# A change to a kernel

A Trainium2 kernel in raw Bass. Each change is traced through the code before it is run; then its result is given, and at the end why.

## The inputs

From the reference program:

~~~python
D_MODEL = 1024
BATCH = 1
SEQ = 512
DEPTH = 2
N_MIXERS = 2
HEAD_DIM = 64
N_HEADS = D_MODEL // HEAD_DIM
N_KV_HEADS = N_HEADS // 4
GROUP = N_HEADS // N_KV_HEADS
Q_DIM = N_HEADS * HEAD_DIM
KV_DIM = N_KV_HEADS * HEAD_DIM
QKV_DIM = Q_DIM + 2 * KV_DIM
WINDOW = 128
BLOCK = 128
ROT_DIM = HEAD_DIM // 4
ROPE_THETA = 500000.0
CONV_CH = D_MODEL
CONV_WIDTH = 31
D_FF = 2816
FFN_RES_WEIGHT = 0.5
NORM_EPS = 1e-6
LN_EPS = 1e-5
N_ATTN_LAYERS = (DEPTH + 1) // 2
N_CONV_LAYERS = DEPTH // 2
kernel_name = "hybrid_swa_sink_conformer_conv_macaron"
_drawn_inputs = setup_inputs
def setup_inputs(seed: int = 0) -> dict:
    key = jax.random.key(seed)
    ks = jax.random.split(key, 20)
    def nrm(k, shape, scale):
        return jax.random.normal(k, shape, jnp.float32) * scale
    na, nc = N_ATTN_LAYERS, N_CONV_LAYERS
    return {
        "x": nrm(ks[0], (BATCH, SEQ, D_MODEL), 1.0),
        "norm_pre": 1.0 + nrm(ks[1], (DEPTH, 3, D_MODEL), 0.05),
        "norm_post": 1.0 + nrm(ks[2], (DEPTH, 3, D_MODEL), 0.05),
        "w_ffn_in": nrm(ks[3], (DEPTH, 2, D_MODEL, 2 * D_FF), D_MODEL ** -0.5),
        "w_ffn_out": nrm(ks[4], (DEPTH, 2, D_FF, D_MODEL), D_FF ** -0.5),
        "attn_w_qkv": nrm(ks[5], (na, D_MODEL, QKV_DIM), D_MODEL ** -0.5),
        "attn_b_qkv": nrm(ks[6], (na, QKV_DIM), 0.02),
        "attn_w_o": nrm(ks[7], (na, Q_DIM, D_MODEL), Q_DIM ** -0.5),
        "attn_b_o": nrm(ks[8], (na, D_MODEL), 0.02),
        "attn_sinks": nrm(ks[9], (na, N_HEADS), 0.5),
        "conv_w_pw1": nrm(ks[10], (nc, D_MODEL, 2 * CONV_CH), D_MODEL ** -0.5),
        "conv_b_pw1": nrm(ks[11], (nc, 2 * CONV_CH), 0.02),
        "conv_w_dw": nrm(ks[12], (nc, CONV_WIDTH, CONV_CH), CONV_WIDTH ** -0.5),
        "conv_b_dw": nrm(ks[13], (nc, CONV_CH), 0.02),
        "conv_ln_g": 1.0 + nrm(ks[14], (nc, CONV_CH), 0.05),
        "conv_ln_b": nrm(ks[15], (nc, CONV_CH), 0.02),
        "conv_w_pw2": nrm(ks[16], (nc, CONV_CH, D_MODEL), CONV_CH ** -0.5),
        "conv_b_pw2": nrm(ks[17], (nc, D_MODEL), 0.02),
    }
def setup_inputs(seed=0):
    import zlib
    import numpy as np
    out = dict(_drawn_inputs(seed))
    spreads = {}
    factors = {'attn_sinks': 3.917, 'conv_b_pw1': 4.851, 'conv_ln_b': 5.182, 'conv_b_pw2': 3.273}
    for name, (base, spread) in spreads.items():
        noise = np.random.default_rng([zlib.crc32(name.encode()), seed]).standard_normal(out[name].shape)
        drawn = base * np.exp(spread * noise) if base else spread * noise
        out[name] = __import__('jax').numpy.asarray(drawn.astype(out[name].dtype))
    for name, factor in factors.items():
        out[name] = (out[name] * factor).astype(out[name].dtype)
    return out
~~~

## The kernel

This version passes the check below. Parts that the changes do not touch are left out, as marked.

~~~python
from contextlib import ExitStack
import numpy as np
import concourse.bass as bass
from concourse import mybir
F32 = mybir.dt.float32
F32R = mybir.dt.float32r
BF16 = mybir.dt.bfloat16
ALU = mybir.AluOpType
ACT = mybir.ActivationFunctionType
AX = mybir.AxisListType
P = 128
D = 1024
T = 512
KD = D // P
# ... lines 15 to 17 left out
HEADS, KV, HD = 16, 4, 64
GROUP = HEADS // KV
ROT, THETA = HD // 4, 500000.0
NB = T // P
CW = 31
RING = 4
# ... lines 24 to 30 stand in the diff
HALF = P // 2
PAIRS = GROUPS // 2
# ... lines 33 to 41 stand in the diff
QKV_SLOTS, DOWN_SLOTS, PW1_SLOTS = 12, KD, 2 * KD
FFN0 = 0
QKV = FFN0 + FFN_SLOTS
WO = QKV + QKV_SLOTS
FFN1 = WO + DOWN_SLOTS
FFN2 = FFN1 + FFN_SLOTS
PW1 = FFN2 + FFN_SLOTS
PW2 = PW1 + PW1_SLOTS
# ... lines 50 to 61 left out
def build_program(nc, stream, xT, cols_in, rope_c, rope_s, ident_in, ident_b_in, mask_in, mats_in, conv_in,
                  u_dram, z_dram, outT):
    ctx = ExitStack()
    with ctx:
        def sb(name, shape, dt=F32):
            return ctx.enter_context(nc.sbuf_tensor(name, shape, dt))
        def sem(name):
            return ctx.enter_context(nc.semaphore(name))
# ... lines 70 to 76 left out
        G, U = sb("gate_tmp", [P, 2, T]), sb("up_tmp", [P, 2, T])
        ss = sb("sum_sq", [P, T])
        sq = sb("sq_tmp", [P, 2, T])
        r_pre = sb("r_pre", [P, T])
        cols = sb("cols", [P, N_COLS])
        rc, rs = sb("rope_cos", [P, T]), sb("rope_sin", [P, T])
        ident = sb("ident", [P, P])
        ident_b, mask = sb("ident_b", [P, P], BF16), sb("mask", [P, 2, 2 * P], BF16)
        ones = sb("ones", [P, 1])
        eps, tiny = sb("eps", [P, 2]), sb("tiny", [P, 2])
        qT = sb("qT", [P, KD, T])
        kT = sb("kT", [P, 2, T])
        V = sb("V", [P, NB, KV * HD])
        r_col, root_col = sb("r_col", [P, NB]), sb("root_col", [P, NB])
        mx, neg_m, neg_sinks = sb("mx", [P, 2, 4]), sb("neg_m", [P, 2, 4]), sb("neg_sinks", [P, HEADS])
        sink_in, sink_e = sb("sink_in", [P, 2, 4]), sb("sink_e", [P, 2, 4])
        row_sum, den = sb("row_sum", [P, 2, 4]), sb("den", [P, 2, 4])
        fv = f[:, :, :].rearrange("p a n -> p (a n)")
        prob = [fv[:, i * 1024:(i + 1) * 1024].rearrange("p (j k) -> p j k", j=4) for i in range(2)]
        probT = [fv[:, 2048 + i * 1024:2048 + (i + 1) * 1024].rearrange("p (kb c) -> p kb c", kb=2)
                 for i in range(2)]
        probT_halves = [fv[:, 2048 + i * 1024:2048 + (i + 1) * 1024].rearrange("p (b r q) -> p r b q", r=2, q=HALF)
                        for i in range(2)]
# ... lines 100 to 106 stand in the diff
        w_nat = [[conv_c[:, at + c * CW + i:at + c * CW + i + 1] for i in range(CW)] for c in range(NAT)]
# ... lines 108 to 139 stand in the diff
        WO_BANKS = 4, 5
        A_LAST, B_LAST, BCAST_LAST = (6, 7, 0), (1, 2, 3), bank[0]
        OUT_BANKS = 6, 7, 1, 2
        PE_OUT, PE_FULL = len(OUT_BANKS), 2
        gains = [G[:, :, :].rearrange("p a n -> p (a n)")[:, k * P:(k + 1) * P] for k in range(PE_OUT)]
        last_sq = sq[:, 1, :], sq[:, 0, :], U[:, 0, :]
# ... lines 146 to 154 left out
        s_ones, s_zeros = sem("ones_written"), sem("zeros_written")
# ... lines 156 to 162 left out
        s_evac = sem("slot_evacuated")
# ... lines 164 to 168 left out
        s_stat, s_root, s_diag = sem("sum_sq_done"), sem("root_done"), sem("rms_inverted")
        s_bc, s_rpre = sem("rms_broadcast"), sem("r_pre_ready")
# ... lines 171 to 173 left out
        s_swap = [sem(f"qk_swapped{i}") for i in range(10)]
        s_vs, s_v = sem("v_scaled"), sem("v_ready")
        s_qk, s_m, s_exp, s_p = sem("scores_ready"), sem("max_ready"), sem("exp_done"), sem("probs_ready")
        s_t, s_tb = sem("probs_transposed"), sem("probT_copied")
        s_pv, s_ohi, s_o = sem("pv_done"), sem("o_hi_ready"), sem("o_ready")
# ... lines 179 to 192 stand in the diff
        s_dl, s_var = sem("rest_mean_ready"), sem("var_ready")
        s_lroot, s_linv, s_lbc = sem("std_ready"), sem("std_inverted"), sem("mean_and_std_broadcast")
        s_z, s_zact, s_zhi, s_zlo = sem("z_normalised"), sem("z_activated"), sem("z_hi_ready"), sem("z_lo_ready")
        s_out = sem("out_stored")
        s_gain, s_fn = sem("gains_ready"), sem("f_normalised")
        s_sum, s_final = sem("residual_summed"), sem("output_ready")
        HALVES = slice(0, T // 2), slice(T // 2, T)
        def by_phase(v):
            return v.rearrange("p (q n) -> p q n", q=PH)
        def by_token(v):
            return v.rearrange("p (n q) -> p q n", q=PH)
# ... lines 204 to 209 left out
        def _(sp):
            PRE = SUBS * KD
            sp.dma_start(cols[:, 0:PRE], cols_in[:, 0:PRE]).then_inc(s_pre, 16)
            for k in range(KD):
                at = slice(k * P, (k + 1) * P)
                sp.dma_start(h[:, k, :], xT[at, :]).then_inc(s_h0[k], 16)
                sp.dma_start(first_raw[:, :, at], stream[0:RING, :, at].rearrange("s p n -> p s n")
                             ).then_inc(s_raw0[k], 16)
                if k == 2:
                    sp.dma_start(cols[:, PRE:], cols_in[:, PRE:]).then_inc(s_cols, 16)
            for s in range(RING):
                sp.dma_start(raw[:, s, :], stream[RING + s, :, :]).then_inc(s_raw[s], 16)
            def load(n, s):
                sp.wait_ge(s_lo, n + (1 - RING))
                sp.dma_start(raw[:, s, :], stream[bass.ds(n, 1), :, :].rearrange("a p n -> p (a n)")
                             ).then_inc(s_raw[s], 16)
            def loads(turn0, turn1):
                with sp.Fori(turn0, turn1) as i:
                    for s in range(RING):
                        load(RING * i + s, s)
            def by_groups(dram, j):
                return dram[j, :, :].rearrange("(g c) (q n) -> (c q) g n", g=GROUPS, q=PH)
            def load_matrices(i):
                for k in range(MATS + PAIRS * (i - 1) if i else 0, min(MATS + PAIRS * i, PAIRS * CONVS)):
                    if i:
                        sp.wait_ge(s_cv, k - MATS + 1)
                    sp.dma_start(mats[k % MATS], mats_in[k // PAIRS, k % PAIRS, :, :]).then_inc(s_mats[k % MATS], 16)
            def store_u(i):
                sp.wait_ge(s_u, NAT + i + 1)
# ... lines 239 to 247 stand in the diff
            def load_y(i):
                sp.wait_ge(s_zd[i % 4], 16 * (i // 4 + 1))
                sp.dma_start(y[:, NAT + i, :], z_dram[i, :, :]).then_inc(s_y[NAT + i], 16)
            conv_turn = (PW1 + 2 * RING) // RING
            loads(2, conv_turn)
# ... lines 253 to 260 stand in the diff
                    load_matrices(0)
# ... lines 262 to 278 stand in the diff
                sp.dma_start(outT[m * P:(m + 1) * P, tok], h[:, m, tok]).then_inc(s_out, 16)
            for m in range(PE_FULL, KD):
                store(s_ha, PE_FULL, m, HALVES[0])
            for m in range(PE_OUT, KD):
                store(s_h, PE_OUT, m, HALVES[1])
            sp.wait_ge(s_out, 16 * (KD - PE_FULL + KD - PE_OUT + PE_OUT))
        @block.gpsimd
        def _(pool):
            pool.wait_ge(s_h0[KD - 1], 16)
            for dst, src in ((ident_b, ident_b_in), (ident, ident_in), (rc, rope_c), (rs, rope_s)):
                pool.dma_start(dst[:, :], src[:, :]).then_inc(s_const, 16)
# ... lines 290 to 297 left out
            nc.gpsimd.memset(spare, 0.0).then_inc(s_zeros, 1)
            pool.wait_ge(s_mm, QKV)
            nc.gpsimd.memset(a_lo[:, :, :].bitcast(F32), 0.0).then_inc(s_zeros, 1)
            pool.wait_ge(s_zeros, 2)
# ... lines 302 to 304 left out
            for t in range(NB):
                if t % 2:
                    pool.wait_ge(s_evac, QKV + 11 + t // 2)
                else:
                    pool.wait_ge(s_vs, t // 2 + 1)
# ... lines 310 to 316 stand in the diff
        CONSTS = 6 * 16
        @block.tensor
        def _(pe):
            def mm3(out, lw, lx, first, last):
                nc.tensor.matmul(out, lw[0], lx[0], start=first, stop=False)
# ... lines 322 to 326 left out
            def keep_warm(count, out=7):
                for _ in range(count):
                    nc.tensor.matmul(bank[out][:, :], ident_b[:, :], mask[:, :, :], start=True, stop=True)
            def add_columns(src, first, last, blocks=range(NB)):
                for t in blocks:
                    for part in range(2):
                        to = slice(part * HALF, (part + 1) * HALF)
                        ins = nc.tensor.matmul(STAT[to, t:t + 1], src[:, t * P + part * HALF:t * P + (part + 1) * HALF],
                                               ones[:, 0:1], start=(first and t == blocks[0]), stop=last,
                                               skip_group_check=True)
                return ins
            def broadcast(out=BCAST, blocks=range(NB)):
                for t in blocks:
                    ins = nc.tensor.matmul(out[:, t * P:(t + 1) * P], r_col[:, t:t + 1].broadcast_to([P, P]),
# ... lines 341 to 368 left out
            def four_slots(n0, x, out, hi_ready, lo_ready):
                for k in range(KD - 2):
                    pe.wait_ge(*hi_ready(k))
                    for s in range(RING):
                        if k == 0:
                            pe.wait_ge(s_lo, n0 + s + 1)
                            pe.wait_ge(s_evac, n0 + s - RING + 1)
# ... lines 376 to 386 left out
            def first_four(n0, sub):
# ... lines 388 to 390 left out
                def upper(k, tok):
                    for s in range(RING):
# ... lines 393 to 397 left out
                        for part in range(2):
                            nc.tensor.matmul(bank[FIRST_BANKS[s]][:, tok], w[KD * s + k][part], x_hi[:, k, tok],
                                             start=(k == 0 and tok == A and part == 0), stop=False,
                                             skip_group_check=True)
# ... lines 402 to 449 left out
            def body(n, s):
                pe.wait_ge(s_lo, n + 1)
                pe.wait_ge(s_evac, n + (1 - RING))
                for k in range(KD):
                    last = x_block(s, k)
                last.then_inc(s_mm, 1)
# ... lines 456 to 548 left out
            def output():
                A, B = HALVES
                sub, done = SUBS - 1, [0, 0]
                def residual(k, tok):
                    nc.tensor.matmul(bank[OUT_BANKS[k]][:, tok], ident[:, :], h[:, k, tok], start=True, stop=False,
                                     skip_group_check=True)
                def gained(k, half):
# ... lines 556 to 559 left out
                    nc.tensor.matmul(bank[OUT_BANKS[k]][:, tok], gains[k], f[:, k, tok], start=False, stop=True,
                                     skip_group_check=True).then_inc(s_sum, 1)
# ... lines 562 to 638 left out
            def attention():
                def transposes(t):
# ... lines 641 to 643 left out
                    for kb in range(0 if t >= NB else 1, 2):
                        for j in range(4):
                            for rows in range(2):
                                at, c = slice(rows * HALF, (rows + 1) * HALF), 4 * kb + j
# ... lines 648 to 650 left out
                def values(t):
# ... lines 652 to 654 left out
                    if t < 2:
                        pe.wait_ge(s_evac, QKV + 10 + t + 1)
# ... lines 657 to 694 left out
                values(steps - 1)
                out_product(4, KD)
                for m in range(2, KD - 2):
                    down_slot(WO + m, m % RING)
                last_two(WO, 1)
# ... lines 700 to 714 stand in the diff
                        for m in range(SHIFTS):
                            for odd, rows, out in ((0, 0, 0), (0, 1, 1), (1, 0, 1), (1, 1, 0)):
                                at, to = slice(rows * HALF, (rows + 1) * HALF), slice(out * HALF, (out + 1) * HALF)
# ... lines 718 to 782 stand in the diff
                                           v[:, :], start=True, stop=True)
# ... lines 784 to 791 stand in the diff
                broadcast_phases(bank[6], dl).then_inc(s_lbc, 1)
                pe.wait_ge(s_linv, 1)
                broadcast_phases(bank[7], std).then_inc(s_lbc, 1)
                keep_warm(11, out=5)
# ... lines 796 to 798 left out
                last_two(PW2, 4, at=lambda a, k, tok: by_phase(a[:, k, :])[:, :, tok.start // PH:tok.stop // PH])
# ... lines 800 to 810 left out
        def _(act):
# ... lines 812 to 823 left out
            def root_of(stat_count, at=slice(0, NB)):
# ... lines 825 to 827 left out
                nc.scalar.activation(root_col[:, at], STAT[:, at], ACT.Sqrt, bias=eps[:, 0:1], scale=1.0 / D
                                     ).then_inc(s_root, 1)
            def keep_r_pre(sub):
                act.wait_ge(s_bc, 3 * sub + 1)
                nc.scalar.activation(r_pre[:, :], BCAST[:, :], ACT.Copy).then_inc(s_rpre, 1)
            def sqrt_table():
                nc.scalar.activation(tiny[:, 0:1], eps[:, 0:1], ACT.Sqrt)
            def pair_steps(n, s, turn, q, chunk, first=False, second=True):
                if not first:
                    next_slot(n, s, turn)
                act.wait_ge(s_evac, n + 1)
# ... lines 839 to 841 left out
                nc.scalar.activation(a_hi[:, chunk, :], U[:, (s // 2) % 2, :], ACT.Copy).then_inc(s_ahi, 1)
                if second:
                    next_slot(n + 1, s + 1, turn)
            def down(n0, last_of=None):
# ... lines 846 to 852 left out
                for m in range(KD - 3 if final else KD - 2):
# ... lines 854 to 858 left out
                    act.wait_ge(s_evac, n + 1)
                    nc.scalar.activation(ss[:, :] if m == 0 else sq[:, m % 2, :], f[:, m, :], ACT.Square
                                         ).then_inc(s_fsq, 1)
                if final:
                    for k in range(PE_OUT):
                        ins = nc.scalar.activation(gains[k], ident[:, :], ACT.Copy, scale=col("post", sub * KD + k))
# ... lines 865 to 941 left out
            def qkv(n0):
                for c in range(QKV_SLOTS):
# ... lines 944 to 946 left out
                    if 1 <= c <= 10:
                        act.wait_ge(s_evac, n)
# ... lines 949 to 951 left out
                    if c == QKV_SLOTS - 1:
# ... lines 953 to 955 left out
                        for t in range(NB):
                            nc.scalar.activation(V[:, t, :], v_out(t), ACT.Copy, scale=r_col[:, t:t + 1]
                                                 ).then_inc(s_evac if t % 2 else s_vs, 1)
                    elif c >= RING:
                        next_slot(n, s, n // RING)
            def exps(t):
# ... lines 962 to 964 left out
                for b in range(2):
                    for cc in range(2):
                        j = 2 * b + cc
                        nc.scalar.activation(prob[t % 2][:, j, 2 * P - keys(t // 4):],
                                             scored(bank[(4, 0)[t % 2] + b], t // 4)[:, cc, :], ACT.Exp,
                                             bias=neg_m[:, t % 2, j:j + 1], scale=HD ** -0.5,
# ... lines 971 to 997 left out
            def conv(n0):
                def square(j):
                    act.wait_ge(s_zc, j + 1)
                    if j >= 3:
                        act.wait_ge(s_zsqadd, j - 2)
                    nc.scalar.activation(zsq[j % 2] if j else zsq_sum, zg[j], ACT.Square).then_inc(s_zsq, 1)
                for j in range(KD):
# ... lines 1005 to 1008 left out
                    act.wait_ge(s_evac, n + 1)
                    g = G[:, j % 2, :]
                    nc.scalar.activation(g, g, ACT.Sigmoid, bias=col("b_pw1", KD + j)).then_inc(s_sig, 1)
                sqrt_table()
                for c in range(NAT):
                    act.wait_ge(s_nat, c + 1)
                    nc.scalar.activation(nat_sq[c], y[:, c, :], ACT.Square).then_inc(s_nsq, 1)
# ... lines 1016 to 1022 stand in the diff
                    nc.scalar.activation(f[:, m, :], y[:, m, :], ACT.Silu,
                                         bias=col("ln_b", m), scale=col("ln_g", m)).then_inc(s_zact, 1)
                    act.wait_ge(s_zact, m + 1)
                    nc.scalar.activation(a_hi[:, m, :], f[:, m, :], ACT.Copy).then_inc(s_zhi, 1)
# ... lines 1027 to 1029 left out
            for k in range(KD):
                at = slice(k * P, (k + 1) * P)
                act.wait_ge(s_h0[k], 16)
                x_part(0, k, slice(0, T), s_xhi)
                act.wait_ge(s_raw0[k], 16)
                if k < KD - 1:
                    nc.scalar.activation(w_hi[:, :, at], first_raw[:, :, at], ACT.Copy).then_inc(s_hi0, 1)
                else:
                    for s in range(RING):
                        nc.scalar.activation(w_hi[:, s, at], first_raw[:, s, at], ACT.Copy).then_inc(s_hi, 1)
# ... lines 1040 to 1057 left out
        def _(dve):
            chain = [0]
            def link(ins):
                chain[0] += 1
                ins.then_inc(s_dve, 1)
                dve.wait_ge(s_dve, chain[0])
# ... lines 1064 to 1071 left out
            def invert(count, at=slice(0, NB)):
                dve.wait_ge(s_root, count)
                if count > 1:
                    dve.wait_ge(s_bc, count - 1)
                nc.vector.reciprocal(r_col[:, at], root_col[:, at]).then_inc(s_diag, 1)
# ... lines 1077 to 1081 left out
            def add_h_square(sub, k):
# ... lines 1083 to 1085 left out
                nc.vector.tensor_tensor(f[:, 0, :], f[:, 0, :], f[:, k, :], ALU.add).then_inc(s_hacc, 1)
# ... lines 1087 to 1243 left out
            def qkv(n0):
# ... lines 1245 to 1252 left out
                def rotated(c):
                    x = kT[:, c, :] if c < 2 else qT[:, c - 2, :]
                    nc.vector.tensor_tensor(x, U[:, 0, :], U[:, 1, :], ALU.add).then_inc(s_rope, 1)
# ... lines 1256 to 1273 left out
            def maxima(t):
# ... lines 1275 to 1284 left out
                nc.vector.tensor_tensor(sink_in[:, i, :], sinks, neg_m[:, i, :], ALU.add).then_inc(s_m, 1)
            def normalise(t):
# ... lines 1287 to 1290 left out
                for j in range(4):
                    at = slice(2 * P - keys(t // 4), 2 * P)
                    ins = nc.vector.tensor_scalar(prob[i][:, j, at], prob[i][:, j, at], den[:, i, j:j + 1], None,
                                                  ALU.mult)
                ins.then_inc(s_p, 1)
            def attention():
                def out_lo(t):
                    n, cp = divmod(t, 4)
                    at = slice(2 * cp, 2 * cp + 2), slice(n * P, (n + 1) * P)
                    dve.wait_ge(s_ohi, t + 1)
                    nc.vector.tensor_tensor(a_lo[:, at[0], at[1]],
                                            bank[2 + t % 2][:, 0:2 * P].rearrange("p (c q) -> p c q", c=2),
                                            a_hi[:, at[0], at[1]].bitcast(F32), ALU.subtract).then_inc(s_o, 1)
# ... lines 1304 to 1313 left out
            def conv(n0):
                def gate(j):
                    dve.wait_ge(s_sig, j + 1)
                    if j < NAT:
                        nc.vector.scalar_tensor_tensor(out=u_nat[j][:, CW - 1:], in0=U[:, j % 2, :],
# ... lines 1319 to 1327 stand in the diff
                                                   op0=ALU.add, op1=ALU.mult).then_inc(s_u, 1)
                def by_pairs(z):
                    return z.rearrange("p (i odd) n -> p odd i n", odd=2)
# ... lines 1331 to 1336 stand in the diff
                                            ).then_inc(s_bm, 1)
                def centred(j):
                    dve.wait_ge(s_bm, j - EARLY + 1)
                    dve.wait_ge(s_cv, PAIRS * (j + 1))
                    nc.vector.tensor_tensor(by_pairs(zg[j]), convolved(j), by_pairs(zg[j]), ALU.add).then_inc(s_zc, 1)
                def biased(j):
# ... lines 1343 to 1348 stand in the diff
                                            ALU.subtract).then_inc(s_zc, 1)
                def add_squares(j):
                    dve.wait_ge(s_zsq, j + 1)
                    if j >= 2:
                        dve.wait_ge(s_zsqadd, j - 1)
                    nc.vector.tensor_tensor(zsq_sum, zsq_sum, zsq[j % 2], ALU.add).then_inc(s_zsqadd, 1)
                def taps(k0, count):
                    for k in range(k0, k0 + count):
# ... lines 1357 to 1363 stand in the diff
                        else:
                            dve.wait_ge(s_tap, k - NAT + 1)
                            ins = nc.vector.scalar_tensor_tensor(out=nat_acc[c], in0=u_nat[c][:, i:i + T],
                                                                 scalar=w_nat[c][i], in1=nat_acc[c],
                                                                 op0=ALU.mult, op1=ALU.add)
                        ins.then_inc(s_tap, 1)
                    return k0 + count
                def direct_centred(c):
                    dve.wait_ge(s_tap, NAT * CW)
                    dve.wait_ge(s_m0bc, 1)
                    nc.vector.tensor_tensor(y[:, c, :].rearrange("p (q n) -> p q n", q=PH),
                                            nat_acc[c].rearrange("p (n q) -> p q n", q=PH),
                                            BCAST.rearrange("p (q n) -> p q n", q=PH), ALU.subtract
                                            ).then_inc(s_nat, 1)
                k = 0
                for j in range(KD):
                    for e in range(2):
                        n = n0 + 2 * j + e
# ... lines 1382 to 1430 stand in the diff
                nc.vector.reciprocal(std[:, :], std[:, :]).then_inc(s_linv, 1)
                for m in range(KD):
                    if m >= NAT:
                        dve.wait_ge(s_y[m], 16)
                    if m == 0:
                        dve.wait_ge(s_lbc, 1)
                    link(nc.vector.tensor_tensor(y[:, m, :], y[:, m, :], bank[6][:, :], ALU.subtract))
                    if m == 0:
                        dve.wait_ge(s_lbc, 2)
                    nc.vector.tensor_tensor(y[:, m, :], y[:, m, :], bank[7][:, :], ALU.mult).then_inc(s_z, 1)
# ... lines 1441 to 1447 left out
            nc.vector.memset(eps[:, 0:1], EPS)
            nc.vector.memset(eps[:, 1:2], LN_EPS)
            nc.vector.memset(ones[:, :], 1.0).then_inc(s_ones, 1)
            nc.vector.memset(U[:, 0, :], 0.0).then_inc(s_warm, 1)
            dve.wait_ge(s_pre, 16)
            for k in range(KD):
                at = slice(k * P, (k + 1) * P)
# ... lines 1455 to 1468 left out
            for sub in HALF_WEIGHT:
                at = cols[:, COLS["post"] + sub * KD:COLS["post"] + (sub + 1) * KD]
                ins = nc.vector.tensor_scalar(at, at, 0.5, None, ALU.mult)
            ins.then_inc(s_half, 1)
# ... lines 1473 to 1504 left out
def tables():
# ... lines 1506 to 1508 left out
    rc, rs = np.ones((P, T), np.float32), np.zeros((P, T), np.float32)
# ... lines 1510 to 1517 left out
    return rc, rs, np.eye(P, dtype=np.float32), mask
def tap_matrices(w):
# ... lines 1520 to 1538 left out
def kernel(x, norm_pre, norm_post, w_ffn_in, w_ffn_out, attn_w_qkv, attn_b_qkv, attn_w_o, attn_b_o, attn_sinks,
# ... lines 1540 to 1565 left out
    rc, rs, ident, mask = tables()
    same_q = group_tables()
# ... lines 1568 to 1570 left out
    ins = {"stream": stream, "xT": np.ascontiguousarray(x[0].T), "cols_in": np.ascontiguousarray(col_in),
# ... lines 1572 to 1581 left out
~~~

## The check

Each version is built for the chip and then run in the instruction-level simulator with its race detector on. The run must end, and the outputs must be finite and agree with the reference within bounds. A version can fail by a data race, a semaphore race, a deadlock, NaN or inf, wrong values, a read of memory that it has not written, or a refusal by the build. The simulator fills memory that was never written with NaN and refuses most reads of bytes that still belong to an earlier tile.

## Change 1, to the kernel above

~~~diff
--- before.py
+++ after.py
@@ -24,7 +24,7 @@
 BLK = 8
 SLOT = BLK * P
 EPS, LN_EPS = 1e-6, 1e-5
-PH = 4
+PH = 8
 NT = T // PH
 GC = P // PH
 GROUPS = P // GC
@@ -33,9 +33,9 @@
 SHIFTS = (CW - 2 + PH) // PH + 1
 PAD = SHIFTS - 1
 TAPS = SHIFTS * PH
-NAT = 2
+NAT = 1
 CONVS = KD - NAT
-EARLY = 4
+EARLY = 3
 SUBS = 6
 HALF_WEIGHT = (0, 2, 3, 5)
 FFN_SLOTS = 2 * KF + KD * len(FFN_GROUPS)
@@ -100,7 +100,7 @@
         Vf = V[:, :, :].rearrange("p a n -> p (a n)")
         u = [Vf[:, i * T:(i + 1) * T] for i in range(2)]
         al = a_lo[:, :, :].bitcast(F32).rearrange("p a n -> p (a n)")
-        ug = al[:, 0:2 * GROUPS * (PAD + NT)].rearrange("p (i g n) -> p i g n", i=2, g=GROUPS)
+        ug = al[:, 0:CONVS * GROUPS * (PAD + NT)].rearrange("p (i g n) -> p i g n", i=CONVS, g=GROUPS)
         conv_c = sb("conv_consts", [P, P + CONVS * GROUPS + NAT * (CW + 1)])
         same_q, b_dw = conv_c[:, 0:P], conv_c[:, P:P + CONVS * GROUPS]
         at = P + CONVS * GROUPS
@@ -108,32 +108,34 @@
         at += NAT * CW
         b_nat = [conv_c[:, at + c:at + c + 1] for c in range(NAT)]
         at += NAT
-        extra = sb("tap_matrix", [P, SHIFTS * P])
-        spare = extra[:, 0:2 * T]
+        spare = sb("spare", [P, 2 * T])[:, :]
         swapped = [*(a_lo[:, k, :].bitcast(F32) for k in range(KD)), spare[:, 0:T], spare[:, T:2 * T]]
         MAT = 2 * SHIFTS * HALF
-        extra2 = sb("tap_matrix2", [P, MAT])
-        mats = [*(fv[:, i * MAT:(i + 1) * MAT] for i in range(3)), extra[:, :], extra2[:, :]]
-        MATS = len(mats)
+        more = sb("tap_matrices", [P, 2 * MAT])[:, :]
         kf = kT[:, :, :].rearrange("p a n -> p (a n)")
         zg = [z.rearrange("p (g n) -> p g n", g=GROUPS) for z in
-              (kf[:, 0:T], kf[:, T:2 * T], rc[:, :], rs[:, :], U[:, 1, :], G[:, 1, :])]
+              (kf[:, 0:T], kf[:, T:2 * T], rc[:, :], rs[:, :], U[:, 1, :], G[:, 1, :], u[1])]
         zsq_sum, *zsq = [z.rearrange("p (g n) -> p g n", g=GROUPS) for z in (G[:, 0, :], U[:, 0, :], ss[:, :])]
         m0 = sb("mean_early", [P, NT])
-        dl, dl_sq, var = sb("mean_rest", [P, PH]), sb("mean_rest_sq", [P, PH]), sb("var", [P, PH])
+        dl, dl_sq, var = sb("mean_rest", [NT, PH]), sb("mean_rest_sq", [NT, PH]), sb("var", [NT, PH])
         std = var
-        early = sq[:, 0, :].rearrange("p (j n) -> p j n", j=EARLY)
+        early = sq[:, 0, :].rearrange("p (j n) -> p j n", n=NT)
         y = qT
         yv = y[:, :, :].rearrange("p a n -> p (a n)")
-        u_nat = [yv[:, NAT * T + c * (CW - 1 + T):NAT * T + (c + 1) * (CW - 1 + T)] for c in range(NAT)]
+        u_nat = [yv[:, c * (CW - 1 + T):(c + 1) * (CW - 1 + T)] for c in range(NAT)]
+        yfree = yv[:, NAT * (CW - 1 + T):]
+        mats = [room[:, i * MAT:(i + 1) * MAT]
+                for room, first, count in ((fv, 0, 2), (yfree, 0, 4), (fv, 2, 4), (spare, 0, 1), (more, 0, 2))
+                for i in range(first, first + count)]
+        MATS = len(mats)
         nat_acc = [y[:, KD - NAT + c, :] for c in range(NAT)]
-        nat_sq, nat_sum = nat_acc, sq[:, 1, :]
+        nat_sq = nat_acc
         first_raw = qT[:, :, :].rearrange("p a n -> p (a n)").rearrange("p (s n) -> p s n", s=RING)
         warm = U[:, 0, :].bitcast(BF16)
         two_banks = [ctx.enter_context(nc.psum_tensor(f"bank{i}{i + 1}", [P, 2, T], F32)) for i in range(0, 8, 2)]
         pair = two_banks[3]
         bank = [two_banks[i // 2][:, i % 2, :] for i in range(8)]
-        conv_out = [two_banks[i] for i in (3, 2, 3, 2, 3, 0)]
+        conv_out = [two_banks[i] for i in (3, 3, 3, 3, 0, 1, 3)]
         STAT, BCAST, BCAST_B = bank[4], bank[5], bank[0]
         FIRST_BANKS = 6, 7, 2, 3
         A_BANKS, B_BANKS = (6, 7), (0, 1)
@@ -179,14 +181,14 @@
         s_sig, s_u = sem("gate_sigmoid"), sem("u_ready")
         s_mats = [sem(f"tap_matrix_loaded{i}") for i in range(MATS)]
         s_ud = [sem(f"u_in_dram{i}") for i in range(2)]
-        s_ug = [sem(f"u_groups_loaded{i}") for i in range(2)]
+        s_ug = [sem(f"u_groups_loaded{i}") for i in range(CONVS)]
         s_zd = [sem(f"z_in_dram{i}") for i in range(4)]
         s_y = [sem(f"y_loaded{j}") for j in range(KD)]
         s_bm = sem("bias_less_mean")
         s_cv, s_zg = sem("group_convolved"), sem("z_groups_ready")
         s_early = sem("early_groups_added")
         s_tap, s_m0bc, s_nat = sem("tap_added"), sem("early_mean_broadcast"), sem("direct_chunk_centred")
-        s_nsq, s_nsum = sem("direct_chunk_squared"), sem("direct_chunks_added")
+        s_nsq = sem("direct_chunk_squared")
         s_m0mm, s_m0, s_zc = sem("early_mean_summed"), sem("early_mean_ready"), sem("z_centred")
         s_zsq, s_sqmm, s_dlmm = sem("z_squared"), sem("z_sq_summed"), sem("rest_summed")
         s_zsqadd = sem("z_sq_added")
@@ -239,9 +241,7 @@
                 sp.dma_start(u_dram[i, :, :], u[i % 2]).then_inc(s_ud[i % 2], 16)
             def load_groups(i):
                 sp.wait_ge(s_ud[i % 2], 16 * (i // 2 + 1))
-                if i >= 2:
-                    sp.wait_ge(s_cv, PAIRS * (i - 1))
-                sp.dma_start(ug[:, i % 2, :, PAD:], by_groups(u_dram, i)).then_inc(s_ug[i % 2], 16)
+                sp.dma_start(ug[:, i, :, PAD:], by_groups(u_dram, i)).then_inc(s_ug[i], 16)
             def store_z(i):
                 sp.wait_ge(s_zc, i + 1)
                 sp.dma_start(by_groups(z_dram, i), zg[i]).then_inc(s_zd[i % 4], 16)
@@ -253,8 +253,11 @@
             for j in range(KD):
                 n = PW1 + 2 * RING + 2 * j
                 load(n, n % RING)
-                if j >= RING:
-                    load_matrices(j - RING + 1)
+                if j > RING:
+                    load_matrices(j - RING)
+                if j == KD - 1:
+                    for i in range(EARLY):
+                        store_z(i)
                 load(n + 1, (n + 1) % RING)
                 if j == 0:
                     sp.wait_ge(s_root, 3 * 4 + 1)
@@ -262,17 +265,20 @@
                 if j >= NAT:
                     store_u(j - NAT)
                     load_groups(j - NAT)
-            load_matrices(CONVS - 1)
-            for i in range(EARLY):
-                store_z(i)
+            load_matrices(KD - RING)
             sp.wait_ge(s_nat, NAT)
+            sp.wait_ge(s_cv, PAIRS * (EARLY + 2))
             for i in range(EARLY):
                 load_y(i)
+            store_z(3)
             store_z(4)
+            load_y(3)
+            store_z(5)
+            load_y(4)
+            load_y(5)
+            store_z(6)
             sp.wait_ge(s_sqmm, 1)
-            load_y(4)
-            store_z(5)
-            load_y(5)
+            load_y(CONVS - 1)
             loads(conv_turn + PW1_SLOTS // RING, SLOTS // RING)
             def store(done, first, m, tok):
                 sp.wait_ge(done, (SUBS - 1) * KD + m - first + 1)
@@ -310,7 +316,7 @@
                 nc.gpsimd.tensor_tensor(V[:, t, :], V[:, t, :], cols[:, COLS["b_v"]:COLS["b_v"] + KV * HD], ALU.add
                                         ).then_inc(s_v, 1)
             pool.wait_ge(s_mm, PW1)
-            for i in range(2):
+            for i in range(CONVS):
                 nc.gpsimd.memset(ug[:, i, :, 0:PAD], 0.0).then_inc(s_zeros, 1)
             for c in range(NAT):
                 nc.gpsimd.memset(u_nat[c][:, 0:CW - 1], 0.0).then_inc(s_zeros, 1)
@@ -700,15 +706,16 @@
             def convolution(n0, sub):
                 def convolve(j, halves=range(PAIRS)):
                     if 0 in halves:
-                        pe.wait_ge(s_ug[j % 2], 16 * (j // 2 + 1))
+                        pe.wait_ge(s_ug[j], 16)
                         if j == 0:
-                            pe.wait_ge(s_zeros, 4)
-                        if j == 1:
-                            pe.wait_ge(s_rpre, sub + 1)
-                        if j >= 2:
-                            pe.wait_ge(s_zg, j - 1)
-                        if j == CONVS - 1:
-                            pe.wait_ge(s_evac, n0 + 14)
+                            pe.wait_ge(s_zeros, 2 + CONVS)
+                            pe.wait_ge(s_evac, n0 + 2)
+                        elif j <= EARLY:
+                            pe.wait_ge(s_zg, j)
+                        elif j < CONVS - 1:
+                            pe.wait_ge(s_evac, n0 + PW1_SLOTS - (2 if j == EARLY + 1 else 0))
+                        else:
+                            pe.wait_ge(s_zc, EARLY + 1)
                     for i in halves:
                         k = PAIRS * j + i
                         pe.wait_ge(s_mats[k % MATS], 16 * (k // MATS + 1))
@@ -718,65 +725,57 @@
                                 block = odd * SHIFTS + m
                                 last = nc.tensor.matmul(conv_out[j][to, odd, i * NT:(i + 1) * NT],
                                                         mats[k % MATS][at, block * HALF:(block + 1) * HALF],
-                                                        ug[at, j % 2, 2 * i + odd, m:m + NT],
+                                                        ug[at, j, 2 * i + odd, m:m + NT],
                                                         start=(m == 0), stop=(m == PAD), skip_group_check=True)
                         last.then_inc(s_cv, 1)
                 def sum_groups(out, src, first, last):
                     for g in range(GROUPS):
-                        for part in range(2):
-                            to = slice(part * HALF, (part + 1) * HALF)
-                            ins = nc.tensor.matmul(out[to, 0:PH], src[:, g, to], same_q[:, 0:PH],
-                                                   start=(first and g == 0), stop=(last and g == GROUPS - 1),
-                                                   skip_group_check=True)
+                        ins = nc.tensor.matmul(out[0:NT, 0:PH], src[:, g, :], same_q[:, 0:PH],
+                                               start=(first and g == 0), stop=(last and g == GROUPS - 1),
+                                               skip_group_check=True)
                     return ins
+                def sum_centred(j):
+                    pe.wait_ge(s_zc, j + 1)
+                    return sum_groups(BCAST, zg[j], False, j == CONVS - 1)
                 def sum_early():
-                    pe.wait_ge(s_zg, EARLY)
+                    pe.wait_ge(s_rpre, sub + 1)
                     for j in range(EARLY):
                         pe.wait_ge(s_early, j + 1)
                         last = nc.tensor.matmul(BCAST[:, 0:NT], same_q, early[:, j, :], start=(j == 0),
                                                 stop=(j == EARLY - 1))
                     last.then_inc(s_m0mm, 1)
-                def sum_rest(j):
-                    pe.wait_ge(s_zc, j + 1)
-                    sum_groups(BCAST, zg[j], False, j == CONVS - 1).then_inc(s_dlmm, 1)
-                def sum_direct(out, src, ready, first):
-                    pe.wait_ge(s_nsum, ready)
+                def sum_direct(out, src):
                     for q in range(PH):
-                        for part in range(2):
-                            to = slice(part * HALF, (part + 1) * HALF)
-                            ins = nc.tensor.matmul(out[to, q:q + 1], src[:, q * NT + to.start:q * NT + to.stop],
-                                                   ones[:, 0:1], start=(first and q == 0), stop=False,
-                                                   skip_group_check=True)
-                    return ins
-                def sum_squares(added):
-                    if added:
-                        pe.wait_ge(s_root, 3 * sub + 1)
-                        sum_direct(STAT, nat_sq[0], 2, True)
-                        pe.wait_ge(s_zsqadd, CONVS - 2)
-                        sum_groups(STAT, zsq_sum, False, False)
-                        return
-                    pe.wait_ge(s_zsq, CONVS)
-                    sum_groups(STAT, zsq[(CONVS - 1) % 2], False, True).then_inc(s_sqmm, 1)
+                        nc.tensor.matmul(out[0:NT, q:q + 1], src[:, q * NT:(q + 1) * NT], ones[:, 0:1],
+                                         start=(q == 0), stop=False, skip_group_check=True)
                 first_body(n0, sub)
-                body(n0 + 6, 2)
+                for n in range(6, 8):
+                    body(n0 + n, n % RING)
                 for i in range(EARLY):
-                    for n in range(2 * i + 7, 2 * i + 9):
+                    for n in range(2 * i + 8, 2 * i + 10):
                         body(n0 + n, n % RING)
                     convolve(i)
+                body(n0 + 14, 2)
+                sum_early()
                 body(n0 + 15, 3)
-                sum_early()
-                convolve(4, range(0, 1))
                 pe.wait_ge(s_m0, 1)
                 spread_phases(BCAST, m0).then_inc(s_m0bc, 1)
-                convolve(4, range(1, 2))
-                convolve(5, range(0, 1))
+                for i in range(EARLY, CONVS - 1):
+                    convolve(i)
                 pe.wait_ge(s_nat, NAT)
-                sum_direct(BCAST, nat_sum, 1, True).then_inc(s_dlmm, 1)
-                sum_rest(4)
-                convolve(5, range(1, 2))
-                sum_squares(True)
-                sum_rest(5)
-                sum_squares(False)
+                sum_direct(BCAST, y[:, 0, :])
+                sum_centred(3)
+                sum_centred(4)
+                pe.wait_ge(s_root, 3 * sub + 1)
+                pe.wait_ge(s_nsq, NAT)
+                sum_direct(STAT, nat_sq[0])
+                convolve(CONVS - 1)
+                sum_centred(5)
+                pe.wait_ge(s_zsqadd, CONVS - 2)
+                sum_groups(STAT, zsq_sum, False, False)
+                sum_centred(6).then_inc(s_dlmm, 1)
+                pe.wait_ge(s_zsq, CONVS)
+                sum_groups(STAT, zsq[(CONVS - 1) % 2], False, True).then_inc(s_sqmm, 1)
             def spread_phases(out, v):
                 for q in range(PH):
                     ins = nc.tensor.matmul(out[:, q * NT:(q + 1) * NT], ident[:, q:q + 1].broadcast_to([P, P]),
@@ -784,8 +783,8 @@
                 return ins
             def broadcast_phases(out, v):
                 for q in range(PH):
-                    ins = nc.tensor.matmul(out[:, q * NT:(q + 1) * NT], v[:, q:q + 1].broadcast_to([P, P]),
-                                           ident[:, :], start=True, stop=True)
+                    ins = nc.tensor.matmul(out[:, q * NT:(q + 1) * NT], v[:, q:q + 1].broadcast_to([NT, P]),
+                                           ident[0:NT, 0:NT], start=True, stop=True)
                 return ins
             def layer_norm():
                 pe.wait_ge(s_dl, 1)
@@ -1016,7 +1015,7 @@
                 for i in range(CONVS):
                     square(i)
                 act.wait_ge(s_var, 1)
-                nc.scalar.activation(std[:, :], var[:, :], ACT.Sqrt, bias=eps[:, 1:2]).then_inc(s_lroot, 1)
+                nc.scalar.activation(std[:, :], var[:, :], ACT.Sqrt, bias=eps[0:NT, 1:2]).then_inc(s_lroot, 1)
                 nc.scalar.activation(tiny[:, 1:2], eps[:, 0:1], ACT.Silu)
                 for m in range(KD):
                     act.wait_ge(s_z, m + 1)
@@ -1319,9 +1318,10 @@
                                                        scalar=col("b_pw1", j), in1=G[:, j % 2, :],
                                                        op0=ALU.add, op1=ALU.mult).then_inc(s_u, 1)
                         return
-                    if j >= NAT + 2:
-                        dve.wait_ge(s_ud[j % 2], 16 * ((j - NAT) // 2))
-                    nc.vector.scalar_tensor_tensor(out=u[j % 2].rearrange("p (q n) -> p n q", q=PH),
+                    i = j - NAT
+                    if i >= 2:
+                        dve.wait_ge(s_ud[i % 2], 16 * (i // 2))
+                    nc.vector.scalar_tensor_tensor(out=u[i % 2].rearrange("p (q n) -> p n q", q=PH),
                                                    in0=U[:, j % 2, :].rearrange("p (n q) -> p n q", q=PH),
                                                    scalar=col("b_pw1", j),
                                                    in1=G[:, j % 2, :].rearrange("p (n q) -> p n q", q=PH),
@@ -1331,6 +1331,10 @@
                 def convolved(j):
                     return conv_out[j][:, :, 0:PAIRS * NT].rearrange("p odd (i n) -> p odd i n", i=PAIRS)
                 def bias_less_mean(j):
+                    if j > EARLY:
+                        dve.wait_ge(s_u, KD)
+                    if j == CONVS - 1:
+                        dve.wait_ge(s_ud[1], 16 * (CONVS // 2))
                     nc.vector.tensor_tensor(zg[j],
                                             b_dw[:, GROUPS * j:GROUPS * (j + 1), None].broadcast_to([P, GROUPS, NT]),
                                             m0[:, None, :].broadcast_to([P, GROUPS, NT]), ALU.subtract
@@ -1343,6 +1347,10 @@
                     dve.wait_ge(s_cv, PAIRS * (j + 1))
                     bias = b_dw[:, GROUPS * j:GROUPS * (j + 1), None].broadcast_to([P, GROUPS, NT])
                     nc.vector.tensor_tensor(by_pairs(zg[j]), convolved(j), by_pairs(bias), ALU.add).then_inc(s_zg, 1)
+                def add_early(j):
+                    dve.wait_ge(s_zg, j + 1)
+                    nc.vector.reduce_sum(early[:, j, :], zg[j].rearrange("p g n -> p n g"), axis=AX.X
+                                         ).then_inc(s_early, 1)
                 def centre(j):
                     dve.wait_ge(s_zg, j + 1)
                     nc.vector.tensor_tensor(zg[j], zg[j], m0[:, None, :].broadcast_to([P, GROUPS, NT]),
@@ -1357,7 +1365,7 @@
                         i, c = divmod(k, NAT)
                         if k == 0:
                             dve.wait_ge(s_u, NAT)
-                            dve.wait_ge(s_zeros, 4 + NAT)
+                            dve.wait_ge(s_zeros, 2 + CONVS + NAT)
                         if i == 0:
                             ins = nc.vector.tensor_scalar(nat_acc[c], u_nat[c][:, 0:T], w_nat[c][0], b_nat[c],
                                                           ALU.mult, ALU.add)
@@ -1382,49 +1390,40 @@
                         if n >= n0 + RING - 1:
                             next_slot(n, n % RING)
                         scale_to((U, G)[e][:, j % 2, :], bank[FIRST_BANKS[n - n0] if n < n0 + RING else n % RING], n, 5)
+                        if e == 0 and 2 <= j < 6:
+                            k = taps(k, 4)
                         if (j, e) == (KD - 1, 0):
-                            k = taps(k, 6)
-                            biased(3)
-                        elif e == 0 and j >= RING:
-                            k = taps(k, 11)
-                            biased(j - RING)
-                        elif e == 0 and j == RING - 1:
-                            k = taps(k, 4)
-                        if e == 0 and j >= RING:
-                            dve.wait_ge(s_zg, j - RING + 1)
-                            nc.vector.reduce_sum(early[:, j - RING, :], zg[j - RING].rearrange("p g n -> p n g"),
-                                                 axis=AX.X).then_inc(s_early, 1)
+                            dve.wait_ge(s_m0mm, 1)
+                            nc.vector.tensor_scalar(m0[:, :], BCAST[:, 0:NT], 1.0 / (EARLY * P), None, ALU.mult
+                                                    ).then_inc(s_m0, 1)
+                            dve.wait_ge(s_m0, 1)
+                            for i in range(EARLY):
+                                centre(i)
+                            bias_less_mean(EARLY)
                     gate(j)
-                    if 2 <= j < KD - 1:
-                        k = taps(k, 3 if j == 2 else 4)
+                    if RING <= j < RING + EARLY:
+                        biased(j - RING)
+                        add_early(j - RING)
+                    if 2 <= j < 6:
+                        k = taps(k, 4 if j < 5 else 3)
                 assert k == NAT * CW
-                dve.wait_ge(s_m0mm, 1)
-                nc.vector.tensor_scalar(m0[:, :], BCAST[:, 0:NT], 1.0 / (EARLY * P), None, ALU.mult
-                                        ).then_inc(s_m0, 1)
-                dve.wait_ge(s_m0, 1)
-                for c in range(NAT):
-                    centre(c)
-                for c in range(NAT):
-                    direct_centred(c)
-                for i in range(NAT, EARLY):
-                    centre(i)
-                dve.wait_ge(s_nat, NAT)
-                nc.vector.tensor_tensor(nat_sum, y[:, 0, :], y[:, 1, :], ALU.add).then_inc(s_nsum, 1)
-                bias_less_mean(4)
-                dve.wait_ge(s_nsq, NAT)
-                nc.vector.tensor_tensor(nat_sq[0], nat_sq[0], nat_sq[1], ALU.add).then_inc(s_nsum, 1)
-                centred(4)
-                for i in range(1, EARLY):
-                    add_squares(i)
-                bias_less_mean(5)
-                add_squares(4)
-                centred(5)
-                dve.wait_ge(s_dlmm, 1 + CONVS - EARLY)
-                nc.vector.tensor_scalar(dl[:, :], BCAST[:, 0:PH], 1.0 / D, None, ALU.mult).then_inc(s_dl, 1)
+                direct_centred(0)
+                for i in range(EARLY + 1, CONVS):
+                    bias_less_mean(i)
+                    centred(i - 1)
+                    if i == EARLY + 1:
+                        for j in range(1, EARLY):
+                            add_squares(j)
+                    if i > EARLY + 1:
+                        add_squares(i - 2)
+                add_squares(CONVS - 2)
+                centred(CONVS - 1)
+                dve.wait_ge(s_dlmm, 1)
+                nc.vector.tensor_scalar(dl[:, :], BCAST[0:NT, 0:PH], 1.0 / D, None, ALU.mult).then_inc(s_dl, 1)
                 dve.wait_ge(s_dl, 1)
                 link(nc.vector.tensor_tensor(dl_sq[:, :], dl[:, :], dl[:, :], ALU.mult))
                 dve.wait_ge(s_sqmm, 1)
-                link(nc.vector.scalar_tensor_tensor(out=var[:, :], in0=STAT[:, 0:PH], scalar=1.0 / D, in1=dl_sq[:, :],
+                link(nc.vector.scalar_tensor_tensor(out=var[:, :], in0=STAT[0:NT, 0:PH], scalar=1.0 / D, in1=dl_sq[:, :],
                                                     op0=ALU.mult, op1=ALU.subtract))
                 nc.vector.tensor_scalar(var[:, :], var[:, :], 0.0, None, ALU.max).then_inc(s_var, 1)
                 dve.wait_ge(s_lroot, 1)
~~~

### Trace

1. The hunks in order.
 - Constants: PH 8, NAT 1, EARLY 3. `ug` has one slot per conv chunk.
 - `spare`, `more`, `mats`, `zg`, `early`, `u_nat` and `conv_out` are laid out anew; `dl`, `dl_sq`, `var` are [NT, PH].
 - Semaphores: `s_ug` and `s_mats` grow, `s_nsum` goes.
 - SP: `load_groups` loses a wait; matrix loads, `store_z` and `load_y` are reordered. Pool: CONVS pad memsets.
 - PE: `convolve` waits, group sums, main order, K=64 broadcasts. ACT: `eps[0:NT]`.
 - DVE: `u[i % 2]`, waits in `bias_less_mean`, `add_early`, tap schedule and tail.

2. Shapes. NT=64, GC=16, GROUPS=8, PAIRS=4, SHIFTS=37//8+1=5, PAD=4, MAT=640, CONVS=7. `ug` takes 7*8*68=3808 of `a_lo`'s 4096 words. `fv` holds six matrices, 3840 of 4096. `yfree` starts at 542 and its four end at 3102, below `nat_acc` at y[:,7,:]=3584. `spare` 1024 holds 640; `more` is exactly 1280. MATS=2+4+4+1+2=13. New tiles take 1024+1280=2304 words, equal to the two removed 1152s; `conv_consts` stays 216 words (128+56+32). No growth. Twelve semaphores are added; the total cannot be formed from the printed lines.

3. Matrix loads. i=0 loads k=0..12, i=1 13..16, i=2 17..20, i=3 21..24, i=4 25..27. Calls are at j=0, 5, 6, 7 and after the loop, so all 28 arrive. Each reload waits `s_cv >= k-12`, the completed use of that slot. PE waits 16*(k//13+1). k=26 on slot 0 is issued only after cv>=14, when the 32 has been consumed. No shared-semaphore overlap.

4. Are the first matrices put over live data? `sp.wait_ge(s_root, 3 * 4 + 1)` precedes them; attention's `qT` reads are far earlier, and f's squares must be summed before that root. `spare` served the q/k swap only. The exact summing lines are left out, but a root over all columns follows their reads.

5. Pads and ug. `s_zeros`: 2 earlier + 7 = 9, then 10 with `u_nat`. PE waits `2 + CONVS`=9 and DVE 10. The removed wait in `load_groups` guarded slot reuse, and each slot is now written once. Pool's wait on `s_mm >= PW1` covers the old `a_lo` readers; the groups DMA follows an evacuated PW1 slot.

6. Convolution banks. j=0..3 use 6,7: j=0 waits evac n0+2, clearing slots 0 and 1; j=1..3 wait `s_zg` 1..3. j=4 uses 0,1 after evac n0+14 (slots 12,13). j=5 uses 2,3 after n0+16. j=6 returns to 6,7 after `s_zc` 4, the completed `centred(3)`. In each pass the four (odd, out) pairs occupy separate bank halves, so the `start` clears do not break an open group; later i clears only finished columns' bits. No collision follows from these waits.

7. Can DVE's early mean deadlock? At (7,0) DVE waits `s_m0mm`. PE reaches `sum_early` after body 14 and convolve(2). Convolve(0) follows body 9; DVE's `biased(0)` is after gate(4), when slots 8 and 9 have been scaled. biased(2) needs cv 12, given after body 13. add_early gives `s_early` 3 at j=6. PE needs nothing from slot 15's evacuation. SP at j=7 sits in `store_z(0)` until centre(0), while slot 15's raw was loaded at j=3 and raw n0+19 at j=5. Its held-back load(n+1) is for PW1+23, which PW1 does not need. It moves on.

8. u buffers. gate(7) has i=6 and waits `s_ud[0]` 48, stores 0,2,4, all issued by SP j=5. gate(6) waits `s_ud[1]` 32, stores 1 and 3. `zg[6]=u[1]` is written after `s_ud[1]` 48, store 5 included. `zg[4]` and `zg[5]` are U and G half 1, written after `s_u` 8.

9. Taps. Before the gate 4*4=16, after it 4+4+4+3=15: 31, the assert holds. `s_u >= 1` suits a single direct chunk.

10. Is y overwritten too soon? load_y(0) writes words 512..1023, across the tail of `u_nat` and matrix slot 2. `s_nat` follows `s_tap` 31. yfree slots 2..5 are used by k=2..5 and 15..18; SP waits cv 20. load_y(6) hits `nat_sq` and waits `s_sqmm`. `s_zd[0]` reaches 16 in load_y(0) before store_z(4) is issued; likewise residues 1 and 2.

11. Tail counts. `s_bm`: chunks 3..6 give 1..4, matching `j - EARLY + 1`. `s_zc` runs 3, then 4..7. add_squares 1..5 gives `s_zsqadd` 5 = CONVS-2. square(3) needs 1, square(6) needs 4, all available before DVE waits for them. PE holds convolve(6) behind zc 5 and nsq 1; DVE reaches add_squares(5) on cv 24 and zsq 6 without convolve(6). centred(6) then gets cv 28, PE sums it, `s_dlmm` 1. No cycle.

12. Arithmetic. The early three chunks, centred on their mean over 384 channels, sum to zero; the rest are y0 plus zg[3..6], exactly what BCAST collects. The output `[0:NT, 0:PH]` is n by q. `sum_direct` starts at q=0 and later columns find clear bits and overwrite; group sums then add on set bits. The Trainium skill's PSUM page says the clear covers the bank over written quadrants, here 0..63, which fits both. STAT takes y0's squares, zsq_sum (0..5) and zsq[0] (6).

13. Broadcast. `v[:, q:q+1].broadcast_to([NT, P])` against `ident[0:NT, 0:NT]` gives [128,64] at phase q, the order in which z_dram holds y. Spread reads `m0` row q; partition c*8+q has phase q. BCAST is reused only after s_rpre, s_m0 and s_nat, in that order. `broadcast_phases(bank[6])` follows `s_dl`, later than centred(6)'s read.

14. The host's tap matrices, channel order for the swapped odd halves, and DRAM shapes are left out, as are the PW2 evacuations. Nothing printed fixes them to PH=4.

15. Weighing: no printed line shows a fault. The riskiest new access is the y reload over matrices and `u_nat`, closed by `sp.wait_ge(s_cv, PAIRS * (EARLY + 2))` with `s_nat`. The forecast is a pass, with hidden host tables or a missed ordering as remaining risk.

Verdict before the run: it passes the check (chance of passing: 80 in 100).

### Result

The version passed the check.

## Why change 1 passed

A near version failed with a data race:

~~~text
RaceCondition: Single-core race (core 0)
WRITE(up_tmp) without proper synchronization with prior op READ(up_tmp) which is DVE instruction #1122, but this WRITE is only synchronized with DVE instructions through #1121.
[cut]
~~~

From that version to this one:

~~~diff
--- before.py
+++ after.py
@@ -1332,4 +1332,6 @@
                     return conv_out[j][:, :, 0:PAIRS * NT].rearrange("p odd (i n) -> p odd i n", i=PAIRS)
                 def bias_less_mean(j):
+                    if j > EARLY:
+                        dve.wait_ge(s_u, KD)
                     if j == CONVS - 1:
                         dve.wait_ge(s_ud[1], 16 * (CONVS // 2))
~~~

The easiest place to break is the half of `up_tmp` that also serves as `zg[4]`. `gate(7)` reads `U[:, 1, :]`, and `bias_less_mean(4)` then writes `zg[4]`, the same bytes, on the same engine.

In the earlier kernel the `m0` write was issued after `gate(7)`, and `dve.wait_ge(s_m0, 1)` held DVE until it completed, which covered the older read. The change moves that write and its wait to slot (7, 0), before `gate(7)`. After the last gate, `direct_centred(0)` waits for `s_tap` and `s_m0bc`, and both can be met by work older than the gate.

The new `dve.wait_ge(s_u, KD)` restores the order. Eight gates give eight increments, so 8 includes `gate(7)`. It also covers `zg[5]` in `G[:, 1, :]`. `bias_less_mean(3)` needs no such wait because it writes `rs`.

The near version lacks only this wait. Its message has a write of `up_tmp` after the read by DVE #1122, ordered only through #1121. The write is not named; likely it is `bias_less_mean(4)`, #1122 is `gate(7)`, and #1121 is the last `scale_to`, which `s_sig` covers.

The deciding rule, that issue order on DVE does not order a read and a later overwrite, comes from the message. The Trainium skill's Vector engine page measures only the same-engine read-after-write form. A chip run is not run.

The trace in hindsight. The forecast was right. Step 8 decided it with "`zg[4]` and `zg[5]` are U and G half 1, written after `s_u` 8", the very wait the near version lacks. It closed in one clause, without noting that the `s_m0` wait had moved ahead of `gate(7)`. Step 15 ranked the y reload as riskiest instead; that reload is closed by the cv 20 wait as step 10 says.

The counts of 28 matrices, 31 taps, 3808 words and net 12 semaphores recount correctly.

Step 4, the old `a_lo` readers in step 5, and step 14 rested on left-out lines. The pass settles, for the simulator, the doubts on host tables, space and PW2 evacuation.

To carry over. When a same-engine completion wait is moved ahead of a later read, check every scratch buffer that read uses and that the engine then overwrites. The new wait must cover that last reader, as `s_u` at `KD` does here.
